# A change to a kernel

A Trainium2 kernel in raw Bass. Each change is traced through the code before it is run; then its result is given, and at the end why.

## The inputs

From the reference program:

~~~python
D_MODEL = 2048
BATCH = 1
SEQ = 256
DEPTH = 1
D_CONV = D_MODEL // 2
CONV_GROUPS = 16
CONV_WIDTH = 3
D_ATTN = D_MODEL - D_CONV
N_HEADS = 8
HEAD_DIM = D_ATTN // N_HEADS
D_MIX = D_CONV + D_ATTN
D_IN = 4 * D_CONV + 4 * D_ATTN
MOBA_BLOCK = 256
MOBA_TOPK = 3
Q_CHUNK = 64
EPS = 1e-6
CONV_WIDTH_2 = D_MODEL // 2
CONV_KERNEL = 31
SSM_WIDTH = D_MODEL // 2
SSM_GROUP = 16
SSM_GROUPS = SSM_WIDTH // SSM_GROUP
SSM_STATE = 64
N_BRANCHES = 2
IN_WIDTH = 2 * CONV_WIDTH_2 + SSM_WIDTH + N_BRANCHES * D_MODEL
PEER_HEADS = 8
PEER_KEYS = 128
PEER_EXPERTS = PEER_KEYS * PEER_KEYS
PEER_QDIM = 256
PEER_HALF = PEER_QDIM // 2
PEER_TOPK = 16
PEER_TOKEN_BLOCK = 128
RMS_EPS = 1e-6
LN_EPS = 1e-5
DT_MIN = 1e-3
DT_MAX = 1e-1
_drawn_inputs = setup_inputs
def setup_inputs(seed=0):
    out = dict(first_inputs(seed))
    for name, value in second_inputs(seed + 1).items():
        if name != "x":
            out[name + "_2"] = value
    return out
def setup_inputs(seed=0):
    import zlib
    import numpy as np
    out = dict(_drawn_inputs(seed))
    spreads = {}
    factors = {'norm_mix_2': 3.772,
     'b_gate_2': 26.162,
     'conv_b_dw_2': 13.373,
     'conv_ln_g_2': 13.105,
     'conv_ln_b_2': 24.348,
     'ssm_a_re_2': 64.0,
     'ssm_a_im_2': 19.653,
     'ssm_log_dt_2': 20.602,
     'ssm_b_re_2': 31.662,
     'ssm_b_im_2': 31.44,
     'ssm_c_re_2': 32.6,
     'ssm_c_im_2': 30.749,
     'norm_final_2': 20.167,
     'norm_ffn_2': 13.841}
    for name, (base, spread) in spreads.items():
        noise = np.random.default_rng([zlib.crc32(name.encode()), seed]).standard_normal(out[name].shape)
        drawn = base * np.exp(spread * noise) if base else spread * noise
        out[name] = __import__('jax').numpy.asarray(drawn.astype(out[name].dtype))
    for name, factor in factors.items():
        out[name] = (out[name] * factor).astype(out[name].dtype)
    return out
~~~

## The kernel

This version passes the check below. Parts that the changes do not touch are left out, as marked.

~~~python
from contextlib import ExitStack, contextmanager
import concourse.bass as bass
import concourse.mybir as mybir
F32 = mybir.dt.float32
F32R = mybir.dt.float32r
I32 = mybir.dt.int32
U32 = mybir.dt.uint32
ALU = mybir.AluOpType
ACT = mybir.ActivationFunctionType
AX_X = mybir.AxisListType.X
P = 128
T = 256
TT = T // P
D = 2048
KD = D // P
HALF = D // 2
KH = HALF // P
# ... lines 18 to 20 left out
LN_EPS = 1e-5
GROUPS, STATE, GCH = 64, 64, 16
PAIRS = GROUPS // 2
HPAIRS = PAIRS // 2
CHUNK = 16
# ... lines 26 to 41 stand in the diff
    return (EARLY_ROWS + s - EARLY_PICKS) % ROWS
SEQ = [(0, g) for g in range(EARLY_PICKS)]
for _g in range(TT * PICKS):
    SEQ += [(0, _g + EARLY_PICKS)] * (_g + EARLY_PICKS < TT * PICKS) + [(1, _g)]
# ... lines 46 to 52 stand in the diff
HEAD_ROWS = [range(PEER_K * n, PEER_K * n + PEER_K) for n in range(TT * PEER_H)]
SLAB = 2048
NSLAB = 4
NHIGH = 2
PSLOTS = 2
# ... lines 58 to 65 left out
TILE_WQ = TILE_OUT2 + 16
TILES = TILE_WQ + 16
# ... lines 68 to 75 left out
SPLIT_TILES = [*range(TILE_IN + PLAIN, TILE_IN2), *range(TILE_IN2 + SPLIT_AT, TILE_IN2 + SPLIT_AT + 4), *range(TILE_GATE, TILE_CV),
               *range(TILE_VG + 1, TILE_OUT2, 2), *range(TILE_OUT2, TILE_WQ)]
# ... lines 78 to 105 left out
class Chain:
    def __init__(self, eng, sem):
        self.eng, self.sem, self.n, self.base = eng, sem, 0, 0
    def step(self, ins):
        ins.then_inc(self.sem, 1)
        self.n += 1
    def wait(self, but=0):
        self.eng.wait_ge(self.sem, self.base + (self.n - but))
    def do(self, ins):
        self.step(ins)
        self.wait()
    @contextmanager
    def loop(self, start, end, steps):
        before = self.n
# ... lines 120 to 124 left out
def build(nc, d):
    ctx = ExitStack()
    with ctx:
        def sb(name, shape, dt=F32):
            return ctx.enter_context(nc.sbuf_tensor(name, shape, dt))
        def sem(name):
            return ctx.enter_context(nc.semaphore(name))
# ... lines 132 to 136 left out
        opnd = sb("operand", [P, 2, KD, T])
# ... lines 138 to 145 left out
        small = sb("small", [P, 64])
        ps = ctx.enter_context(nc.psum_tensor("ps", [P, 8, 512], F32))
# ... lines 148 to 151 left out
        slots_f = slots[:, :, :].rearrange("p a b -> p (a b)")
# ... lines 153 to 161 left out
        def slot(s, n=1):
            if isinstance(s, int):
                return slots_f[:, s * T:(s + n) * T]
            return slots_f[:, bass.ds(s * T, n * T)]
        sdev, rstd = norm_ws[:, 0:512], norm_ws[:, 512:1024]
        sq_acc = norm_ws[:, 256:512]
# ... lines 168 to 174 stand in the diff
        att_vtok = work[:, 768:1024].rearrange("p (a b) -> p a b", a=2)
        att_s, att_p, att_pt = work[:, 1024:1408], work[:, 1408:1792], work[:, 1792:2176]
        b_nat = work[:, 2176:3200].rearrange("p (c r h) -> p c r h", c=2, r=PAIRS)
        mask = work[:, 3200:3584]
        b_diag = work[:, 4096:6144].rearrange("p (c r h) -> p c r h", c=2, r=PAIRS)
        xs = work[:, :].rearrange("p (j c r k) -> p j c r k", j=CHUNK, c=2, r=HPAIRS)
        h_tok = work[:, 0:4096].rearrange("p (a b) -> p a b", a=TT)
        y_tok = work[:, 4096:8192].rearrange("p (a b) -> p a b", a=TT)
        ssm_raw = slots_f[:, 56 * T:56 * T + 3 * PAIRS].rearrange("p (a b) -> p a b", a=3)
        ssm_tmp = slots_f[:, 58 * T:58 * T + 10 * PAIRS].rearrange("p (a b) -> p a b", a=10)
        x_sq = work[:, 0:4 * T].rearrange("p (a b) -> p a b", a=4)
        bt = slots_f[:, 56 * T:64 * T].rearrange("p (c a b) -> p c a b", c=2, a=KH)
# ... lines 187 to 192 stand in the diff
        tk = slots_f[:, TOPK0 * T:64 * T]
        tk_s, tk_if = tk[:, 0:256], tk[:, 256:512]
        tk_iu = tk[:, 512:768].bitcast(U32)
        tk_cand, tk_best = tk[:, 768:1024], tk[:, 1024:1152]
        tk_pos, tk_hi, tk_lo = (tk[:, 1152 + 128 * n:1280 + 128 * n].bitcast(U32) for n in range(3))
# ... lines 198 to 201 left out
        zero_row = tk[:, 3088:3600]
        onehot = norm_ws[:, :]
        rows_a = op_a.rearrange("p a b -> p (a b)")
        rows_b = op_b.rearrange("p a b -> p (a b)")
        rows = [rows_high[:, n, :] for n in range(2)] + [r[:, n * D:(n + 1) * D] for r in (rows_a, rows_b) for n in range(2)] \
            + [slots_f[:, 5 * D:6 * D]] + [w_raw[:, n, :] for n in range(NSLAB)] + [slots_f[:, n * D:(n + 1) * D] for n in (0, 1, 3, 4)]
        ps_p = ps[:, 0:PSLOTS, 0:T]
        ps_w = ps[:, 0:PSLOTS, :].rearrange("p a (c t) -> p a c t", c=2)
        ps_m = ps[:, 2:4, :]
        ps_n, ps_s, ps_pt, ps_o = ps[:, 4, :], ps[:, 5, 0:384], ps[:, 6, 0:384], ps[:, 7, 0:T]
        ps_v = ps[:, 0:4, :]
        ps_bu = [ps[:, bank, :] for bank in (4, 5, 6, 7)]
        ps_x = ps[:, 4:6, :]
        x_in = [sem(f"x_in{g}") for g in range(4)]
        raw_landed = [sem(f"raw_landed{b}") for b in range(NSLAB)]
        params_in, ssm_in, b_in, c_in, subk_in, gain_in = (sem(n) for n in ("params_in", "ssm_in", "b_in", "c_in", "subk_in", "gain_in"))
        consts_ready, mask_ready, c_signed = sem("consts_ready"), sem("mask_ready"), sem("c_signed")
        consts_set, mask_set = sem("consts_set"), sem("mask_set")
        eps_ready = sem("eps_ready")
        x_paired, x_squared = sem("x_paired"), sem("x_squared")
        gained, x_turned, x_out = sem("gained"), sem("x_turned"), sem("x_out")
        proj_done, proj_freed = sem("proj_done"), sem("proj_freed")
        w_high_ready, w_low_ready = sem("w_high_ready"), sem("w_low_ready")
        o_high_ready, o_low_ready = sem("o_high_ready"), sem("o_low_ready")
        misc_done, misc_freed = sem("misc_done"), sem("misc_freed")
        bu_done, bu_freed, cy_done, skip_ready = sem("bu_done"), sem("bu_freed"), sem("cy_done"), sem("skip_ready")
        squared, sq_summed, acc_summed = sem("squared"), sem("sq_summed"), sem("acc_summed")
        rooted, rstd_ready, h_scaled = sem("rooted"), sem("rstd_ready"), sem("h_scaled")
        dve_step = sem("dve_step")
        bdiag_ready, powers_ready = sem("bdiag_ready"), sem("powers_ready")
        head_squared, head_summed, qk_ready, v_copied, v_turned, v_ready = (
            sem(n) for n in ("head_squared", "head_summed", "qk_ready", "v_copied", "v_turned", "v_ready"))
        scores_done, nmax_ready, exp_ready, probs_ready, probs_turned, pt_ready, out_done, out_ready = (
            sem(n) for n in ("scores_done", "nmax_ready", "exp_ready", "probs_ready", "probs_turned", "pt_ready",
                             "out_done", "out_ready"))
        half_read, zc_silu = sem("half_read"), sem("zc_silu")
        za_silu, yconv_raw, y_final = sem("za_silu"), sem("yconv_raw"), sem("y_final")
        scanned, z_ready, conv_done, centred, ln_scaled, conv_act = (
# ... lines 240 to 252 stand in the diff
        M_TOK, M_S = list(range(M_B + 4, M_B + 8)), []
        def tokens_after(n):
            return (12, 13) if n == 3 else (14, 15) if n == 5 else ()
        for n in range(16):
            for u in tokens_after(n):
# ... lines 258 to 262 left out
        def _(sp):
            for g in range(4):
                sp.dma_start(x_t[:, 4 * g:4 * g + 4, :], d["x"][:, 4 * g:4 * g + 4, :]).then_inc(x_in[g], 16)
            w_in, w_out, w_in2, w_val, w_gate, w_cv, w_out2, w_q = (d[n] for n in (
                "w_in", "w_out", "w_in_2", "ssm_w_val_2", "ssm_w_gate_2", "conv_w_out_2", "w_out_2", "peer_w_q_2"))
            def load(w, slab, last_tile):
                at = len(slab_ends)
                if at >= NSLAB:
                    sp.wait_ge(proj_done, slab_ends[at - NSLAB])
                sp.dma_start(w_raw[:, at % NSLAB, :], w[slab]).then_inc(raw_landed[at % NSLAB], 16)
                slab_ends.append(last_tile)
            slab_ends = []
            for t in range(32):
                if t == NSLAB:
                    sp.dma_start(b_nat, d["ssm_b"]).then_inc(b_in, 16)
                load(w_in, 4 * KH + t, TILE_IN + t + 1)
            for part in (0, 2, 1, 3):
                for t in range(KH):
                    load(w_in, part * KH + t, TILE_IN + len(slab_ends) + 1)
            for t in range(16):
                load(w_out, t, TILE_OUT + t + 1)
                if t == 8:
                    sp.wait_ge(y_final, 1 + KH)
                    sp.dma_start(ct, d["ssm_c"]).then_inc(c_in, 16)
            for t, (kind, n) in enumerate(BRANCH):
                load(w_in2, BRANCH_SLAB[kind] + n, TILE_IN2 + t + 1)
            for t in range(32):
                load(w_in2, 3 * KH + t, TILE_GATE + t + 1)
            for j in range(8):
                load(w_cv, j, TILE_CV + 2 * j + 2)
            for u in range(8):
                for m, w in enumerate((w_val, w_gate)):
                    load(w, u, TILE_VG + 4 * u + 2 * m + 2)
            for t in range(4):
                load(w_out2, t, TILE_OUT2 + t + 1)
            sp.wait_ge(merged, KD)
# ... lines 299 to 314 stand in the diff
            nc.gpsimd.memset(ones[:, :], 1.0).then_inc(consts_ready, 1)
            pool.wait_ge(consts_set, 1)
            nc.gpsimd.affine_select(out=ident[:, :], in_=ident[:, :], compare_op=ALU.not_equal, fill=1.0, base=0,
                                    pattern=[[-1, P]], channel_multiplier=1).then_inc(consts_ready, 1)
            nc.gpsimd.memset(mask, 0.0).then_inc(mask_set, 1)
# ... lines 320 to 326 left out
                           allow_small_or_imprecise_dtypes=True).then_inc(zero_ready, 1)
            nc.gpsimd.memset(zero_row, 0.0).then_inc(zero_ready, 1)
            part_of = {first * PEER_K: n + 1 for n, (first, last) in enumerate(HEAD_PARTS)} | {PICKS: len(HEAD_PARTS) + 1}
            tables = d["peer_u_2"][0], d["peer_v_2"][0]
# ... lines 331 to 345 stand in the diff
        @block.tensor
        def _(pe):
            slabs = []
            def tile(tile0, t, operand, order=None, ready=None, between=None):
# ... lines 350 to 365 stand in the diff
                mm.then_inc(proj_done, 1)
            def split_product(i, sub=0, kts=KD, order=None, ready=None, place=lambda k: k):
                per = SLAB // kts // P
                t = split_tile(i) - (per - 1) + sub
                if sub == 0:
                    slabs.append(t)
                at = split_slab(i) % NSLAB
                high, low = (w.rearrange("p (k n) -> p k n", k=kts)[:, :, sub * P:(sub + 1) * P]
                             for w in (w_high[:, i % NHIGH, :], w_low[:, at, :]))
                out = ps_p[:, (t - TILE_IN) % PSLOTS, :]
                order = list(range(kts)) if order is None else order
                pe.wait_ge(w_high_ready, i + 1)
                pe.wait_ge(proj_freed, t + 1)
                for k in order:
                    if ready is not None:
                        pe.wait_ge(o_low_ready, ready(k))
                    nc.tensor.matmul(out, high[:, k, :], o_high[:, place(k), :], start=(k == order[0]), stop=False)
                    nc.tensor.matmul(out, high[:, k, :], o_low[:, place(k), :], start=False, stop=False)
                pe.wait_ge(w_low_ready, i + 1)
                for k in order:
                    mm = nc.tensor.matmul(out, low[:, k, :], o_high[:, place(k), :], start=False, stop=(k == order[-1]))
                mm.then_inc(proj_done, 1)
            def wide_product(i, order=None, ready=None, place=lambda k: k):
# ... lines 389 to 391 left out
                low = w_low[:, split_slab(i) % NSLAB, :].rearrange("p (k n) -> p k n", k=KD)
                out = ps_w[:, t % PSLOTS]
                order = list(range(KD)) if order is None else order
# ... lines 395 to 401 left out
                for k in order:
                    mm = nc.tensor.matmul(out[:, 1, :], low[:, k, :], o_high[:, place(k), :], start=False, stop=(k == order[-1]))
                mm.then_inc(proj_done, 1)
# ... lines 405 to 410 left out
            def sum_square(n, count, q0, r):
# ... lines 412 to 414 left out
                nc.tensor.matmul(ps_n[:, 0:T], ones[:, :], sq[:, n % SQ, :], start=(n == 0),
                                 stop=(n == count - 1), skip_group_check=True).then_inc(sq_summed, 1)
            def sum_residual(q0, r):
                pe.wait_ge(rooted, r - 1)
                pe.wait_ge(sq_summed, q0 + KD)
                nc.tensor.matmul(ps_n[:, 0:T], ones[:, :], sq_acc, start=True, stop=True, skip_group_check=True).then_inc(acc_summed, 1)
            pe.wait_ge(consts_ready, 2)
            keep_clock(10)
            for n in [*range(0, 8, 2), *range(8, KD)]:
# ... lines 424 to 429 left out
                nc.tensor.matmul(ps_n[:, 0:T], ones[:, :], sq[:, n % SQ, :] if n < 12 else x_sq[:, n - 12, :], start=(n == 0),
                                 stop=(n == KD - 1), skip_group_check=True).then_inc(sq_summed, 2 if n < 8 else 1)
# ... lines 432 to 484 left out
            def ssm_inputs(a):
                pe.wait_ge(proj_freed, freed(TILE_IN2 + BRANCH.index(("ssm", a)) + 1))
                if a == 4:
                    pe.wait_ge(z_ready, 4)
                for c in range(2):
                    for j in range(4):
                        if c == 0 and a > 0:
                            pe.wait_ge(bu_freed, 4 * (a - 1) + j + 1)
                        mm = nc.tensor.matmul(ps_bu[j][:, c * T:(c + 1) * T], bt[32 * j:32 * j + 32, c, a, :],
                                              slot(SSM0 + a)[32 * j:32 * j + 32, :], start=True, stop=True)
                mm.then_inc(bu_done, 1)
            def ssm_outputs(half):
                pe.wait_ge(scanned, half + 1)
                pe.wait_ge(c_signed, 1)
                for n in range(4):
# ... lines 500 to 503 left out
                    for c in range(2):
                        for j in range(4):
                            mm = nc.tensor.matmul(ps_bu[n][32 * j:32 * j + 32, 0:T].rearrange("p (j k) -> p j k", j=CHUNK), ct[:, c, a, 32 * j:32 * j + 32],
                                                  xs[:, :, c, 4 * n + j, :], start=False, stop=(c == 1), skip_group_check=True)
                    mm.then_inc(cy_done, 1)
# ... lines 509 to 519 left out
            for t in range(32):
# ... lines 521 to 526 left out
                elif t == LN_MEAN:
# ... lines 528 to 530 left out
                    for n in range(KH):
                        mm = nc.tensor.matmul(ps_n[:, 0:T], ones[:, :], slot(CONV0 + n), start=(n == 0), stop=(n == KH - 1))
                    mm.then_inc(centred, 1)
# ... lines 534 to 550 left out
            def sum_tokens():
                pe.wait_ge(rooted, 14)
                pe.wait_ge(sq_summed, 56 + KD)
                for t in range(TT):
                    mm = nc.tensor.matmul(ps_n[:, 8 * t:8 * t + 8], sq_acc[:, t * P:(t + 1) * P], ones[:, 0:8], start=True, stop=True)
                mm.then_inc(acc_summed, 1)
            def score(bank, h, t):
                for c in range(2):
                    mm = nc.tensor.matmul(bank[:, (2 * t + c) * P:(2 * t + c + 1) * P],
                                          slot(2 * h + c)[:, t * P:(t + 1) * P], subt[:, 2 * h + c, :], start=True, stop=True)
                return mm
            def head_scores(h):
                pe.wait_ge(proj_freed, freed(TILE_WQ + 2 * h + 2))
# ... lines 564 to 567 left out
            def first_head(t, n):
                cols = slice(t * P, (t + 1) * P)
                at = (SLAB_WQ + n) % NSLAB
                if t == 0:
                    pe.wait_ge(raw_landed[at], 16 * ((SLAB_WQ + n) // NSLAB + 1))
                    slabs.append(TILE_WQ + n)
                    pe.wait_ge(proj_freed, TILE_WQ + n + 1)
                w = w_raw[:, at, :].rearrange("p (k n) -> p k n", k=KD)
                for k in range(KD):
                    if n == t == 0:
                        pe.wait_ge(gained, 2 * KD + k + 1)
                    mm = nc.tensor.matmul(ps_p[:, n % PSLOTS, cols], w[:, k, :], gained_q[:, k, cols], start=(k == 0), stop=(k == KD - 1))
                mm.then_inc(first_done if t == 0 else proj_done, 1)
# ... lines 581 to 605 left out
            for n in range(1, 16):
                if n > 1:
                    tile(TILE_WQ, n, gained_q)
                for u in tokens_after(n):
                    tokens(u)
                if n in SCORE_AFTER:
                    head_scores(SCORE_AFTER.index(n))
            pe.wait_ge(zero_ready, 2)
            pe.wait_ge(misc_freed, M_S[-1] + 1)
            for t in range(TT):
                if t > 0:
                    pe.wait_ge(v_read, t)
                for c in range(4):
                    nc.tensor.matmul(ps_v[:, c, :], zero_row[:, 0:P], zero_row, start=True, stop=False, skip_group_check=True)
                for n, g in enumerate(V_ON_PE):
                    if g // PICKS != t:
                        continue
                    if g == RESIDUAL_AT:
                        for u in range(8):
                            residual_tokens(u)
                    s = AT[1, g]
# ... lines 627 to 640 stand in the diff
                return nc.scalar.activation(dst, src, ACT.Copy)
            act.dma_start(params, d["params"]).then_inc(params_in, 16)
            act.dma_start(ssm_raw, d["ssm_rates"]).then_inc(ssm_in, 16)
            act.wait_ge(eps_ready, 2)
            def split_high(i):
                s = split_slab(i)
                act.wait_ge(raw_landed[s % NSLAB], 16 * (s // NSLAB + 1))
                if i >= NHIGH:
                    act.wait_ge(proj_done, split_tile(i - NHIGH) + 1)
                act_copy(w_high[:, i % NHIGH, :], w_raw[:, s % NSLAB, :]).then_inc(w_high_ready, 1)
            def square(n, q0, src):
                if q0 + n >= SQ:
                    act.wait_ge(sq_summed, q0 if n < SQ else q0 + n - SQ + 1)
                nc.scalar.activation(sq[:, n % SQ, :], src, ACT.Square).then_inc(squared, 1)
# ... lines 655 to 659 left out
            def half_out(t):
                act.wait_ge(proj_done, TILE_IN + t + 1)
                act_copy(slot(t), ps_w[:, t % PSLOTS, 0, :]).then_inc(half_read, 1)
            def read_out(tile0, n, dst, func=ACT.Copy, **kw):
                act.wait_ge(proj_done, tile0 + (n + 1))
                return nc.scalar.activation(dst, ps_p[:, n % PSLOTS, :], func, **kw).then_inc(proj_freed, 1)
            nc.scalar.activation(small[:, 52:53], eps_c, ACT.Square)
            for n in range(12):
# ... lines 668 to 671 left out
                nc.scalar.activation(sq[:, n % SQ, :], x_t[:, n, :], ACT.Square).then_inc(squared, 1 if n < 11 else 5)
# ... lines 673 to 684 left out
            def head_inputs(head):
                act.wait_ge(sq_summed, KD)
                nc.scalar.activation(sq[:, 0, :], slot(head + Q0), ACT.Square).then_inc(head_squared, 1)
                nc.scalar.activation(sq[:, 1, :], slot(head + K0), ACT.Square).then_inc(head_squared, 1)
                act_copy(att_v, slot(head + V0)).then_inc(v_copied, 1)
            def one_head(head):
# ... lines 691 to 698 left out
                for j, (lo, hi) in enumerate(((0, P), (P, 3 * P))):
                    act.wait_ge(nmax_ready, head + 1)
                    nc.scalar.activation(att_p[:, lo:hi], att_s[:, lo:hi], ACT.Exp, bias=att_nmax[:, j:j + 1],
                                         scale=HEAD_DIM ** -0.5, accum_out=att_sum[:, j:j + 1]).then_inc(exp_ready, 1)
# ... lines 703 to 743 left out
            for k in range(KD):
                if k == 0:
                    act.wait_ge(proj_done, TILE_OUT)
# ... lines 747 to 755 left out
            def out_squares(tile0, split0, q0, c0, gained_t, beside=None):
                for n in range(KD):
# ... lines 758 to 761 left out
                    act.wait_ge(proj_freed, freed(tile0 + n + 1))
# ... lines 763 to 814 left out
            for t in range(32):
# ... lines 816 to 824 left out
                elif t == LN_MEAN:
                    act.wait_ge(centred, 1)
                    nc.scalar.activation(sdev[:, 0:T], ps_n[:, 0:T], ACT.Copy, scale=1.0 / HALF).then_inc(rooted, 1)
                elif t == LN_SQUARE:
                    act.wait_ge(centred, 2)
                    for k in range(KH):
                        nc.scalar.activation(slot(LNSQ0 + k), slot(CONV0 + k), ACT.Square).then_inc(squared, 1)
# ... lines 832 to 863 left out
            act.wait_ge(proj_done, TILE_OUT2)
# ... lines 865 to 886 left out
            def residual_out(u):
                if u == 0:
                    act.wait_ge(picks_ready, len(HEAD_PARTS) + 1)
                act.wait_ge(x_turned, u + 1)
                act_copy(y_tok[:, u // 4, 512 * (u % 4):512 * (u % 4) + 512], ps_x[:, u % 2, :]).then_inc(x_out, 1)
            def softmax_exp(part):
                t, first, last = SOFTMAX_PARTS[part]
                cols = slice(t * P + first * PEER_K, t * P + last * PEER_K)
                act.wait_ge(best_ready, part + 1)
                nc.scalar.activation(gates[:, cols], gates[:, cols], ACT.Exp).then_inc(best_exp, 1)
            def head_gelu(head):
                cols = slice(HEAD_ROWS[head][0], HEAD_ROWS[head][-1] + 1)
                act.wait_ge(dots_ready, head + 1)
                nc.scalar.activation(pick_w[:, cols], dots[:, cols], ACT.Gelu_apprx_tanh).then_inc(gelu_ready, 1)
            for n in range(2):
                act.wait_ge(first_done, n + 1)
                act_copy(slot(n)[:, 0:P], ps_p[:, n, 0:P]).then_inc(first_out, 1)
# ... lines 904 to 908 left out
            for n in range(16):
                if n < 2:
                    act.wait_ge(proj_done, TILE_WQ + n + 1)
                    act_copy(slot(n)[:, P:T], ps_p[:, n, P:T]).then_inc(proj_freed, 1)
                else:
                    read_out(TILE_WQ, n, slot(n))
                for u in tokens_after(n):
                    tokens_out(u)
                if n in SCORE_AFTER:
# ... lines 918 to 935 stand in the diff
                for n, g in enumerate(V_ON_PE):
                    if g in picked:
                        if n >= 16:
# ... lines 939 to 947 stand in the diff
                elif head == PEER_H:
                    out_root(0)
            out_root(1)
        @block.vector
        def _(dve):
# ... lines 953 to 956 left out
            v.memset(ps_p, 0.0).then_inc(proj_freed, PSLOTS)
# ... lines 958 to 974 left out
            def sum_out(t):
                if t < PLAIN:
                    dve.wait_ge(proj_done, TILE_IN + t + 1)
                    v.tensor_tensor(slot(t), rstd[:, 0:T], ps_p[:, t % PSLOTS, :], ALU.mult).then_inc(proj_freed, 1)
                else:
                    dve.wait_ge(half_read, t - PLAIN + 1)
                    v.tensor_tensor(slot(t), slot(t), ps_w[:, t % PSLOTS, 1, :], ALU.add).then_inc(proj_freed, 1)
# ... lines 982 to 984 left out
            def split_low(i):
                s = split_slab(i)
                dve.wait_ge(w_high_ready, i + 1)
                v.tensor_tensor(w_low[:, s % NSLAB, :], w_raw[:, s % NSLAB, :], w_high[:, i % NHIGH, :], ALU.subtract).then_inc(w_low_ready, 1)
# ... lines 989 to 992 left out
            def scale_residual(r, c0, operand, first=None):
                invert_root(r)
                for k in range(KD):
                    if k == 10 and first is not None:
                        dve.wait_ge(proj_done, first + 1)
                        v.tensor_tensor(slot(0), rstd[:, 0:T], ps_p[:, 0, :], ALU.mult).then_inc(proj_freed, 1)
# ... lines 999 to 1119 left out
            for c, (p, q, op) in enumerate(((f_re, f_im, ALU.subtract), (f_im, f_re, ALU.add))):
# ... lines 1121 to 1123 left out
                for s in range(2):
                    half = slice(s * STATE, (s + 1) * STATE)
                    own.step(v.tensor_tensor(b_diag[half, c, :, s * GCH:(s + 1) * GCH], pw3[half], pw4[half], op))
                own.wait()
            v.tensor_copy(small[:, 40:41], small[:, 0:1]).then_inc(bdiag_ready, 1)
            for i in range(LAM_AFTER + 6, 25):
                input_tile(i)
            def conv_tap(tap):
                lag = 2 - tap
                for n in range(KH):
# ... lines 1134 to 1137 left out
                    else:
                        ins = v.scalar_tensor_tensor(out=y[:, lag:T], in0=u[:, 0:T - lag], scalar=w, in1=y[:, lag:T],
# ... lines 1140 to 1212 left out
            def add_residual(tile0, split0, q0):
                for n in range(KD + 2):
                    if n < KD:
                        dve.wait_ge(proj_done, tile0 + n + 1)
                        own.do(v.tensor_tensor(x_t[:, n, :], x_t[:, n, :], ps_w[:, n % PSLOTS, 0, :], ALU.add))
                        v.tensor_tensor(x_t[:, n, :], x_t[:, n, :], ps_w[:, n % PSLOTS, 1, :], ALU.add).then_inc(proj_freed, 1)
# ... lines 1219 to 1236 left out
            def scan(half):
                dve.wait_ge(bu_freed, 16 * (half + 1))
                pairs = slice(HPAIRS * half, HPAIRS * half + HPAIRS)
                def rotate(here, source, j, width):
                    by_re, by_im = (prod[n][:, 0:2 * HPAIRS * width].rearrange("p (c r k) -> p c r k", c=2, r=HPAIRS) for n in range(2))
                    part = lambda c: source[:, c].unsqueeze(1).broadcast_to([P, 2, HPAIRS, width])
# ... lines 1243 to 1254 left out
                last = xs[:, CHUNK - 1]
# ... lines 1256 to 1263 left out
                v.tensor_copy(small[:, 41 + half:42 + half], small[:, 0:1]).then_inc(scanned, 1)
            def conv(first, count, low, lags):
                for n in range(first, first + count):
                    dve.wait_ge(proj_freed, freed(TILE_IN2 + BRANCH.index(("sig", n)) + 1))
# ... lines 1268 to 1281 left out
            def centre():
# ... lines 1283 to 1285 left out
                v.tensor_copy(small[:, 46:47], small[:, 0:1]).then_inc(centred, 1)
                v.tensor_copy(small[:, 47:48], small[:, 0:1]).then_inc(rstd_ready, 1)
# ... lines 1288 to 1325 left out
            v.tensor_copy(small[:, 43:44], small[:, 0:1]).then_inc(conv_done, 1)
# ... lines 1327 to 1346 left out
            v.reciprocal(token_rs, token_sd.rearrange("p (t c) -> p t c", t=TT)[:, :, 0]).then_inc(rstd_ready, 1)
# ... lines 1348 to 1361 left out
            def head_picks(t, h):
                if t == h == 0:
                    dve.wait_ge(first_keys, 1)
                else:
                    dve.wait_ge(misc_freed, M_S[h] + 1)
                own.wait()
                two = range(2)
                best16([key_s[:, t, 2 * h + c, :] for c in two], [tk_s[:, (2 * h + c) * 16:(2 * h + c + 1) * 16] for c in two],
                       [tk_iu[:, (2 * h + c) * 16:(2 * h + c + 1) * 16] for c in two])
                own.do(v.tensor_tensor(tk_cand.rearrange("p (a b) -> p a b", a=16),
                                       s4[:, h, 0, :].unsqueeze(2).broadcast_to([P, 16, 16]),
                                       s4[:, h, 1, :].unsqueeze(1).broadcast_to([P, 16, 16]), ALU.add))
                best16([tk_cand], [tk_best[:, h * 16:(h + 1) * 16]], [tk_pos[:, h * 16:(h + 1) * 16]])
            def experts(t, first, last):
                own.wait()
                dve.wait_ge(zero_ready, 1)
                n, at = (last - first) * PEER_K, slice(first * PEER_K, last * PEER_K)
                keys = slice(first * 2 * PEER_K, last * 2 * PEER_K)
                own.step(v.tensor_scalar(tk_hi[:, at], tk_pos[:, at], 4, None, ALU.logical_shift_right))
                own.step(v.tensor_scalar(tk_lo[:, at], tk_pos[:, at], 15, None, ALU.bitwise_and))
                own.do(v.tensor_copy(tk_if[:, keys], tk_iu[:, keys]))
                own.step(v.tensor_copy(tk_hif[:, at], tk_hi[:, at]))
                own.do(v.tensor_copy(tk_lof[:, at], tk_lo[:, at]))
                i4 = tk_if[:, keys].rearrange("p (h c k) -> p h c k", h=last - first, c=2)
                hot = onehot[:, 0:n * 16].rearrange("p (n a) -> p n a", a=16)
                hot4 = onehot[:, 0:n * 16].rearrange("p (h k a) -> p h k a", h=last - first, k=PEER_K)
                for c, (pos, e) in enumerate(((tk_hif, tk_e1), (tk_lof, tk_e2))):
                    own.do(v.tensor_tensor(hot, pos[:, at].unsqueeze(2).broadcast_to([P, n, 16]),
                                           iota16.unsqueeze(1).broadcast_to([P, n, 16]), ALU.is_equal))
                    own.do(v.tensor_tensor(hot4, hot4, i4[:, :, c, :].unsqueeze(2).broadcast_to([P, last - first, PEER_K, 16]), ALU.mult))
                    own.do(v.tensor_reduce(e[:, at], hot, AX_X, ALU.add))
                ids = picks[:, t * P + first * PEER_K:t * P + last * PEER_K]
                ins = v.scalar_tensor_tensor(out=ids, in0=tk_e1[:, at], scalar=float(KEYS), in1=tk_e2[:, at], op0=ALU.mult, op1=ALU.add)
                ins.then_inc(picks_ready, 1)
            def less_best(part):
                t, first, last = SOFTMAX_PARTS[part]
                g = gates[:, t * P + first * PEER_K:t * P + last * PEER_K].rearrange("p (h k) -> p h k", h=last - first)
                best = tk_best[:, first * PEER_K:last * PEER_K].rearrange("p (h k) -> p h k", h=last - first)
                own.wait()
                v.tensor_tensor(g, best, best[:, :, 0:1].broadcast_to([P, last - first, PEER_K]), ALU.subtract).then_inc(best_ready, 1)
            def softmax(part):
                t, first, last = SOFTMAX_PARTS[part]
                g = gates[:, t * P + first * PEER_K:t * P + last * PEER_K].rearrange("p (h k) -> p h k", h=last - first)
                dve.wait_ge(best_exp, part + 1)
                own.do(v.tensor_reduce(head_sum[:, first:last], g, AX_X, ALU.add))
                own.do(v.reciprocal(head_rs[:, first:last], head_sum[:, first:last]))
                own.do(v.tensor_tensor(g, g, head_rs[:, first:last].unsqueeze(2).broadcast_to([P, last - first, PEER_K]), ALU.mult))
            def dot_row(g):
# ... lines 1410 to 1412 left out
                v.scalar_tensor_tensor(out=rows[b], in0=rows[b], scalar=1.0, in1=h_tok[:, g // PICKS, :], op0=ALU.mult,
                                       op1=ALU.mult, accum_out=dots[:, g:g + 1]).then_inc(row_free[b], 1)
            def head_dots(head):
                for s in {ROW[AT[0, g]]: AT[0, g] for g in HEAD_ROWS[head]}.values():
                    dve.wait_ge(row_free[ROW[s]], USES[s] + 1)
                v.tensor_copy(small[:, 48:49], small[:, 0:1]).then_inc(dots_ready, 1)
            def weigh(head):
                dve.wait_ge(gelu_ready, head + 1)
                cols = slice(HEAD_ROWS[head][0], HEAD_ROWS[head][-1] + 1)
                v.tensor_tensor(pick_w[:, cols], pick_w[:, cols], gates[:, cols], ALU.mult).then_inc(w_ready, 1)
            def add_row(g):
                s = AT[1, g]
                b, t = ROW[s], g // PICKS
                dve.wait_ge(gathered[b], 16 * (USES[s] + 1))
                v.scalar_tensor_tensor(out=y_tok[:, t, :], in0=rows[b], scalar=pick_w[:, g:g + 1], in1=y_tok[:, t, :],
# ... lines 1428 to 1447 stand in the diff
                for g in range(first, last):
                    dot_row(g)
                    if g % PEER_K == PEER_K - 1:
                        head_dots(g // PEER_K)
            head_picks(0, 0)
            experts(0, 0, 1)
            dve.wait_ge(misc_freed, M_TOK[3] + 1)
            row_dots(0, 3)
# ... lines 1456 to 1503 stand in the diff
_IN_SLABS = ("w_in", "w_out", "w_in_2", "conv_w_out_2", "ssm_w_val_2", "ssm_w_gate_2", "w_out_2", "peer_w_q_2")
def in_slabs(w):
    kts = w.shape[0] // P
    n = SLAB // kts
    return w.reshape(kts, P, w.shape[1] // n, n).transpose(2, 1, 0, 3).reshape(-1, P, SLAB)
def by_partition(a):
    return a.reshape(-1, P).T
def turned(inputs, np):
# ... lines 1512 to 1524 left out
    for n, name in enumerate(("ssm_c_re_2", "ssm_c_im_2")):
        part = inputs[name][0].reshape(KH, KH, GCH, STATE)
        for g in range(KH):
            c[STATE * (g % 2):STATE * (g % 2) + STATE, n, :, GCH * g:GCH * g + GCH] = part[:, g].transpose(2, 0, 1)
# ... lines 1529 to 1546 left out
~~~

## The check

Each version is built for the chip and then run in the instruction-level simulator with its race detector on. The run must end, and the outputs must be finite and agree with the reference within bounds. A version can fail by a data race, a semaphore race, a deadlock, NaN or inf, wrong values, a read of memory that it has not written, or a refusal by the build. The simulator fills memory that was never written with NaN and refuses most reads of bytes that still belong to an earlier tile. The race detector takes semaphore waits and drains, with what follows from them, as order. Queue order serves between TensorE's matmuls and transposes, except in the row-tile case below; on another engine it does not order a compute instruction's write after an earlier compute instruction's read, whatever the distance. It also counts as data races, when nothing orders them, two engines on one PSUM bank and 32-partition quadrant, reads included; two matmuls from different row tiles of one tiling mode into one bank and quadrant; and two Pool instructions in which different Q7 cores both read or both write the same 16 partitions, the cores being counted from each operand's start partition. A wait on an engine's compute instruction covers its earlier compute instructions. Most reads of SBUF or PSUM bytes last written under another tensor's name are refused, padding included.

## Change 1, to the kernel above

~~~diff
--- before.py
+++ after.py
@@ -26,16 +26,14 @@
 CHUNKS = T // CHUNK
 TAPS2 = 31
 PEER_H, PEER_K, KEYS = 8, 16, 128
-HEAD_PARTS = ((0, 1), (1, 2), (2, 4), (4, 8))
+HEAD_PARTS = ((0, 1), (1, 2), (2, 3), (3, 5), (5, 8))
 SCORE_AFTER = [1, 4, 6, 8, 10, 12, 14, 15]
 PICKS = PEER_H * PEER_K
 EARLY_ROWS, MORE_ROWS = 7, 8
 ROWS = EARLY_ROWS + MORE_ROWS
-EARLY_PICKS = 4 * EARLY_ROWS
+EARLY_PICKS = 32
+PRELOADED = (4, 5, 6)
 SLAB_WQ = 64 + 16 + 56 + 16 + 8 + 16
-UNPACED = 3
-def slab_before(s):
-    return min(6 + (s - UNPACED) // 2, 15)
 def row_of(s):
     if s < EARLY_PICKS:
         return s % EARLY_ROWS
@@ -46,7 +44,7 @@
 AT = {row: s for s, row in enumerate(SEQ)}
 ROW = [row_of(s) for s in range(len(SEQ))]
 USES = [ROW[:s].count(ROW[s]) for s in range(len(SEQ))]
-V_ON_DVE = list(range(TT * PICKS - EARLY_PICKS + 1, TT * PICKS, 2))
+V_ON_DVE = list(range(TT * PICKS - EARLY_PICKS, TT * PICKS, 2))
 V_ON_PE = [g for g in range(TT * PICKS) if g not in V_ON_DVE]
 SOFTMAX_PARTS = [(0, 0, 2), (0, 2, 4), (0, 4, 8), (1, 0, 8)]
 RESIDUAL_AT = 6 * PEER_K
@@ -168,7 +166,7 @@
         sq = norm_ws[:, 1024:2048].rearrange("p (a b) -> p a b", a=SQ)
         eps_c, ln_eps_c = small[:, 0:1], small[:, 1:2]
         att_nmax, att_max, att_sum, att_rsum = small[:, 2:4], small[:, 4:6], small[:, 6:8], small[:, 8:10]
-        out_ss, out_sd, out_rs = small[:, 10:12], small[:, 12:14], small[:, 14:16]
+        out_parts, out_ss, out_sd, out_rs = small[:, 54:58], small[:, 10:12], small[:, 12:14], small[:, 14:16]
         token_sd, token_rs = scan_ws[:, 0:16], small[:, 60:62]
         head_max, head_sum, head_rs = small[:, 16:24], small[:, 24:32], small[:, 32:40]
         att_qk, att_v = work[:, 0:512], work[:, 512:768]
@@ -187,6 +185,8 @@
         ct = slots_f[:, 48 * T:56 * T].rearrange("p (c a b) -> p c a b", c=2, a=KH)
         subt = slots_f[:, SUBT0 * T:(SUBT0 + 8) * T].rearrange("p (a b) -> p a b", a=16)
         key_f = work[:, 4096:8192]
+        w_q_early = [slots_f[:, n * T:(n + 8) * T].rearrange("p (k n) -> p k n", k=KD) for n in (40, 8)]
+        w_q_last = key_f.rearrange("p (t a n) -> p t a n", t=TT, n=P)[:, :, KH:KD, :]
         key_s = key_f.rearrange("p (t a b) -> p t a b", t=TT, a=16)
         diag = slots_f[:, SUBT0 * T:(SUBT0 + 8) * T].rearrange("p (a b) -> p a b", a=16)
         gain_b = x_f[:, 2048:4096]
@@ -240,13 +240,14 @@
             sem(n) for n in ("scanned", "z_ready", "conv_done", "centred", "ln_scaled", "conv_act"))
         val_gated, merged = sem("val_gated"), sem("merged")
         first_done, first_out, first_scored, first_keys = (sem(n) for n in ("first_done", "first_out", "first_scored", "first_keys"))
+        q_landed = [sem(f"q_landed{n}") for n in range(len(PRELOADED))]
         picks_ready, best_ready, best_exp, dots_ready, gelu_ready, w_ready, diag_ready = (
             sem(n) for n in ("picks_ready", "best_ready", "best_exp", "dots_ready", "gelu_ready", "w_ready", "diag_ready"))
         zero_ready = sem("zero_ready")
         gathered = [sem(f"gathered{n}") for n in range(ROWS)]
         row_free = [sem(f"row_free{n}") for n in range(ROWS)]
-        v_summed, v_read, y_ready, out_squared, out_rooted, normed, stored = (
-            sem(n) for n in ("v_summed", "v_read", "y_ready", "out_squared", "out_rooted", "normed", "stored"))
+        v_summed, v_read, y_ready, out_squared, out_added, out_rooted, normed, stored = (
+            sem(n) for n in ("v_summed", "v_read", "y_ready", "out_squared", "out_added", "out_rooted", "normed", "stored"))
         def freed(n):
             return n + PSLOTS
         M_B = 0
@@ -299,16 +300,24 @@
             sp.dma_start(subt, d["peer_sub_keys_2"]).then_inc(subk_in, 16)
             for t in range(4, 16):
                 load(w_out2, t, TILE_OUT2 + t + 1)
+                if t in (8, 10, 12):
+                    n = (t - 8) // 2
+                    slab = w_q[PRELOADED[n]].rearrange("p (k n) -> p k n", k=KD)
+                    if n < len(w_q_early):
+                        sp.dma_start(w_q_early[n], slab).then_inc(q_landed[n], 16)
+                    else:
+                        sp.dma_start(w_q_last, slab.rearrange("p (t a) n -> p t a n", t=TT)).then_inc(q_landed[n], 16)
             for t in range(16):
-                load(w_q, t, TILE_WQ + t + 1)
+                if t not in PRELOADED:
+                    load(w_q, t, TILE_WQ + t + 1)
             sp.wait_ge(x_turned, 8)
             sp.dma_start(gain_b, d["norm_final_2"].partition_broadcast(P)).then_inc(gain_in, 16)
             for t in range(TT):
-                for half in range(2):
-                    cols = slice(half * HALF, (half + 1) * HALF)
-                    sp.wait_ge(normed, 2 * t + half + 1)
+                for part in range(4):
+                    cols = slice(part * 512, (part + 1) * 512)
+                    sp.wait_ge(normed, 4 * t + part + 1)
                     sp.dma_start(d["out"][0, t * P:(t + 1) * P, cols], y_tok[:, t, cols]).then_inc(stored, 16)
-            sp.wait_ge(stored, 16 * 2 * TT)
+            sp.wait_ge(stored, 16 * 4 * TT)
         @block.gpsimd
         def _(pool):
             nc.gpsimd.memset(ident[:, :], 0.0).then_inc(consts_set, 1)
@@ -331,15 +340,14 @@
             for s, (v, g) in enumerate(SEQ):
                 if v == 0 and g in part_of:
                     pool.wait_ge(picks_ready, part_of[g])
-                if UNPACED <= s < EARLY_PICKS:
-                    slab = SLAB_WQ + slab_before(s)
-                    pool.wait_ge(raw_landed[slab % NSLAB], 16 * (slab // NSLAB + 1))
                 if s == EARLY_PICKS:
                     pool.wait_ge(proj_done, TILES)
                     pool.wait_ge(misc_done, M_S[-1] + 1)
                 b = ROW[s]
                 if USES[s] > 0:
                     pool.wait_ge(row_free[b], USES[s])
+                elif b == EARLY_ROWS - 1:
+                    pool.wait_ge(proj_done, TILE_WQ + PRELOADED[0] + 1)
                 nc.gpsimd.indirect_dma_start(
                     rows[b], None, tables[v], bass.IndirectOffsetOnAxis(ap=picks[:, g:g + 1], axis=0),
                 ).then_inc(gathered[b], 16)
@@ -350,16 +358,25 @@
                 kts = operand.shape[1]
                 per = SLAB // kts // P
                 n = t % per
-                if n == 0:
+                early = PRELOADED.index(t) if tile0 == TILE_WQ and t in PRELOADED else None
+                if early is not None:
+                    pe.wait_ge(q_landed[early], 16)
+                elif n == 0:
                     pe.wait_ge(raw_landed[len(slabs) % NSLAB], 16 * (len(slabs) // NSLAB + 1))
                     slabs.append(tile0 + t)
                 w = w_raw[:, (len(slabs) - 1) % NSLAB, :].rearrange("p (k n) -> p k n", k=kts)[:, :, n * P:(n + 1) * P]
+                if early is None:
+                    w = [w[:, k, :] for k in range(kts)]
+                elif early < len(w_q_early):
+                    w = [w_q_early[early][:, k, :] for k in range(kts)]
+                else:
+                    w = [w_q_last[:, k // KH, k % KH, :] for k in range(kts)]
                 pe.wait_ge(proj_freed, tile0 + t + 1)
                 order = list(range(kts)) if order is None else order
                 for k in order:
                     if ready is not None:
                         pe.wait_ge(*ready(k))
-                    mm = nc.tensor.matmul(ps_p[:, t % PSLOTS, :], w[:, k, :], operand[:, k, :], start=(k == order[0]),
+                    mm = nc.tensor.matmul(ps_p[:, t % PSLOTS, :], w[k], operand[:, k, :], start=(k == order[0]),
                                           stop=(k == order[-1]))
                     if between is not None and k == 7:
                         between()
@@ -627,14 +644,18 @@
                     b = ROW[s]
                     pe.wait_ge(diag_ready, n + 1)
                     pe.wait_ge(gathered[b], 16 * (USES[s] + 1))
+                    last = g == V_ON_PE[-1]
                     for c in range(4):
                         mm = nc.tensor.matmul(ps_v[:, c, :], diag[:, n % 16, :], rows[b][:, c * 512:(c + 1) * 512],
-                                              start=False, stop=False, skip_group_check=True)
-                    mm.then_inc(row_free[b], 1)
-                for c in range(4):
-                    mm = nc.tensor.matmul(ps_v[:, c, 0:8], zero_row[:, 0:P], zero_row[:, 0:8], start=False, stop=True,
-                                          skip_group_check=True)
-                mm.then_inc(v_summed, 1)
+                                              start=False, stop=last, skip_group_check=True)
+                        if last:
+                            mm.then_inc(v_summed, 1)
+                    if not last:
+                        mm.then_inc(row_free[b], 1)
+                if t < TT - 1:
+                    for c in range(4):
+                        nc.tensor.matmul(ps_v[:, c, 0:8], zero_row[:, 0:P], zero_row[:, 0:8], start=False, stop=True,
+                                         skip_group_check=True).then_inc(v_summed, 1)
         @block.scalar
         def _(act):
             def act_copy(dst, src):
@@ -918,18 +939,22 @@
                     scores_out(SCORE_AFTER.index(n))
                 if n == 9:
                     softmax_exp(0)
-                elif n == 14:
+                elif n == 13:
                     head_gelu(0)
             def out_root(t):
                 nc.scalar.activation(small[:, 52:53], eps_c, ACT.Sqrt)
-                act.wait_ge(y_ready, t + 1)
-                nc.scalar.activation(onehot, y_tok[:, t, :], ACT.Square, accum_out=out_ss[:, t:t + 1]).then_inc(out_squared, 1)
-                act.wait_ge(out_squared, t + 1)
+                for c in range(4):
+                    act.wait_ge(y_ready, 4 * t + c + 1)
+                    nc.scalar.activation(onehot[:, c * 512:(c + 1) * 512], y_tok[:, t, c * 512:(c + 1) * 512], ACT.Square,
+                                         accum_out=out_parts[:, c:c + 1]).then_inc(out_squared, 1)
+                act.wait_ge(out_added, t + 1)
                 nc.scalar.activation(out_sd[:, t:t + 1], out_ss[:, t:t + 1], ACT.Sqrt, bias=eps_c, scale=1.0 / D).then_inc(out_rooted, 1)
             for head, picked in enumerate(HEAD_ROWS):
                 if head > 0:
                     head_gelu(head)
                 act.wait_ge(w_ready, head + 1)
+                if head == 1:
+                    softmax_exp(1)
                 if picked[0] == RESIDUAL_AT:
                     for u in range(8):
                         residual_out(u)
@@ -939,9 +964,7 @@
                             last = AT[1, V_ON_PE[n - 16]]
                             act.wait_ge(row_free[ROW[last]], USES[last] + 1)
                         nc.scalar.activation(diag[:, n % 16, :], ident[:, :], ACT.Copy, scale=pick_w[:, g:g + 1]).then_inc(diag_ready, 1)
-                if head == 0:
-                    softmax_exp(1)
-                elif head == 2:
+                if head == 2:
                     softmax_exp(2)
                 elif head == PEER_H - 2:
                     softmax_exp(3)
@@ -1428,20 +1451,26 @@
                                        op0=ALU.mult, op1=ALU.add).then_inc(row_free[b], 1)
                 dve.wait_ge(row_free[b], USES[s] + 1)
             def add_sums(t):
-                dve.wait_ge(v_summed, t + 1)
                 if t == 0:
                     dve.wait_ge(x_out, 8)
-                own.do(v.tensor_tensor(y_tok[:, t, :].rearrange("p (c n) -> p c n", c=4), y_tok[:, t, :].rearrange("p (c n) -> p c n", c=4),
-                                       ps_v, ALU.add))
-                v.tensor_copy(small[:, 49:50], small[:, 0:1]).then_inc(v_read, 1)
-            def sums_ready():
-                v.tensor_copy(small[:, 50:51], small[:, 0:1]).then_inc(y_ready, 1)
+                for c in range(4):
+                    cols = slice(c * 512, (c + 1) * 512)
+                    dve.wait_ge(v_summed, 4 * t + c + 1)
+                    v.tensor_tensor(y_tok[:, t, cols], y_tok[:, t, cols], ps_v[:, c, :], ALU.add).then_inc(y_ready, 1)
+                dve.wait_ge(y_ready, 4 * t + 4)
+                if t == 0:
+                    v.tensor_copy(small[:, 49:50], small[:, 0:1]).then_inc(v_read, 1)
+            def add_squares(t):
+                dve.wait_ge(out_squared, 4 * t + 4)
+                v.tensor_reduce(out_ss[:, t:t + 1], out_parts, AX_X, ALU.add).then_inc(out_added, 1)
             def finish(t):
+                if t == 1:
+                    add_squares(t)
                 dve.wait_ge(out_rooted, t + 1)
                 own.do(v.reciprocal(out_rs[:, t:t + 1], out_sd[:, t:t + 1]))
                 dve.wait_ge(gain_in, 16)
-                for half in range(2):
-                    cols = slice(half * HALF, (half + 1) * HALF)
+                for part in range(4):
+                    cols = slice(part * 512, (part + 1) * 512)
                     v.scalar_tensor_tensor(out=y_tok[:, t, cols], in0=y_tok[:, t, cols], scalar=out_rs[:, t:t + 1],
                                            in1=gain_b[:, cols], op0=ALU.mult, op1=ALU.mult).then_inc(normed, 1)
             def row_dots(first, last):
@@ -1456,48 +1485,53 @@
             head_picks(0, 1)
             experts(0, 1, 2)
             less_best(0)
-            row_dots(3, 20)
+            row_dots(3, 19)
             softmax(0)
-            row_dots(20, 23)
             head_picks(0, 2)
-            head_picks(0, 3)
-            experts(0, 2, 4)
-            less_best(1)
-            row_dots(23, EARLY_PICKS)
+            experts(0, 2, 3)
+            row_dots(19, 26)
             weigh(0)
+            row_dots(26, EARLY_PICKS)
             for g in range(EARLY_PICKS, TT * PICKS):
                 row_dots(g, g + 1)
                 if g % PEER_K == 3 and g > 2 * PEER_K:
                     weigh(g // PEER_K - 1)
-                if g == EARLY_PICKS + 5:
+                if g == 34:
+                    head_picks(0, 3)
+                elif g == 38:
+                    head_picks(0, 4)
+                elif g == 42:
+                    experts(0, 3, 5)
+                    less_best(1)
+                elif g in (46, 50, 54):
+                    head_picks(0, 5 + (g - 46) // 4)
+                elif g == 49:
                     softmax(1)
-                elif g in (37, 41, 45, 49):
-                    head_picks(0, 4 + (g - 37) // 4)
-                elif g == 53:
-                    experts(0, 4, 8)
+                elif g == 58:
+                    experts(0, 5, 8)
                     less_best(2)
-                elif g == 69:
+                elif g == 77:
                     softmax(2)
-                elif g in range(58, 106, 6):
-                    head_picks(1, (g - 58) // 6)
-                elif g == 104:
+                elif g in range(62, 110, 6):
+                    head_picks(1, (g - 62) // 6)
+                elif g == 108:
                     experts(1, 0, PEER_H)
                 elif g == 112:
                     less_best(3)
                 elif g == 136:
                     softmax(3)
-                elif g == PICKS + EARLY_PICKS + 1:
+                elif g == PICKS + EARLY_PICKS:
                     add_sums(0)
-                    sums_ready()
-                elif g == PICKS + EARLY_PICKS + 12:
+                elif g == PICKS + EARLY_PICKS + 2:
+                    add_squares(0)
+                elif g == PICKS + EARLY_PICKS + 13:
                     finish(0)
             for g in V_ON_DVE:
-                if g == HEAD_ROWS[-1][0] - 7:
+                if g == HEAD_ROWS[-1][0] - 8:
                     weigh(TT * PEER_H - 1)
                     dve.wait_ge(w_ready, TT * PEER_H)
                 add_row(g)
             add_sums(1)
-            sums_ready()
             finish(1)
 _DIRECT = ["w_in", "w_out", "w_in_2", "conv_w_out_2", "ssm_w_val_2", "ssm_w_gate_2", "w_out_2", "peer_w_q_2", "peer_u_2", "peer_v_2",
            "norm_final_2"]
~~~

### Trace

**Step 1. Hunks in order.**
- Constants: `HEAD_PARTS` goes from four parts to five; `EARLY_PICKS` 28→32; `PRELOADED=(4,5,6)`; pacing is removed. `V_ON_DVE` becomes 224,226..254.
- `out_parts` = small 54:58.
- `w_q_early` = slots 40–47 and 8–15; `w_q_last` = the upper eight planes of each t in `key_f`.
- New semaphores: `q_landed` ×3, `out_added`.
- SP: three preloads during w_out2, skipped loads, output stored in quarters.
- Pool: pacing wait dropped; row 6 waits on `proj_done`.
- PE `tile`: early operands. V sums: `v_summed` per bank.
- ACT: gelu(0) at n=13, `out_root` in quarters, `softmax_exp(1)` moved.
- DVE: `add_sums`, `add_squares`, `finish`, and the pick schedule.

**Step 2. Slab numbering.** Does skipping three loads desynchronise PE? SP numbers a load by `len(slab_ends)`. SLAB_WQ = 176, so w_q 0–3 take 176–179 and t=7 takes 180. PE appends 176 and 177 in `first_head`, then tiles 2 and 3. Tiles 4–6 do not append, so tile 7 sees `len(slabs)`=180. They agree. Load 180 waits for the end of slab 176, `TILE_WQ+1`, which is correct.

**Step 3. Preload shapes.** An early block is 8·256=2048 columns, viewed as 16×128. `key_f` is 4096 = 2·16·128; `[:, :, 8:16]` gives [P,2,8,128]. The source splits (t a) the same way, and PE reads `k // KH, k % KH`. The tile has kts=16, per=1, n=0, so each `w[k]` is [128,128].

**Step 4. Who else owns those bytes?** `rows[6]` is `slots_f[:, 5*D:6*D]`, which is slots 40–47, the same as `w_q_early[0]`. At s=6 USES is 0 and b=6, so Pool waits for `TILE_WQ+5`, after tile 4. Later uses wait on `row_free`. Slots 8–15 are row 12, used only after `proj_done, TILES`, and they are `slot(8)`..`slot(15)`, written after tile 8 or later; tile 5 has read by then. `w_q_last` covers key planes 8–15, heads 4–7; head 4 is scored after n=10, past tile 6. On the earlier side, SP has waited for `merged, KD`, and the t=8 load waits for w_out2 tile 4. The slot constants and `gained_q` are in left-out lines; nothing printed places them on these slots.

**Step 5. Did the removed pacing protect memory?** It waited for a slab to land, not for a read to end. Rows 0–5 are gated by `picks_ready`, which follows scores that PE makes after the w_out2 products. No printed reader is exposed.

**Step 6. Pick parts.** part_of = {0:1, 16:2, 32:3, 48:4, 80:5, 128:6}. DVE calls experts for heads 0, 1, 2, then 3–4 at g=42, 5–7 at 58, and t=1 at 108. Pool needs count 4 at u48, 5 at u80, 6 at u128. All come earlier. Head picks 3 to 7 run at 34, 38, 46, 50, 54, each before its experts call. `residual_out` waits for 6, and six increments exist.

**Step 7. Startup cycle?** Row 6 waits for tile 4. DVE needs row 6 only in `row_dots(3, 19)`, after head 1's scores, which follow n=4. ACT at n=9 needs `best_ready` 1, given before those dots; at n=13 it needs `dots_ready` 1, given at dot 15. softmax(0) needs n=9 and weigh(0) needs n=13. PE needs none of these beyond ACT's frees. No cycle.

**Step 8. Steady state.** SEQ places u(g+32) before v(g), so after dot G all v up to G−33 have been issued. weigh(h) follows dot 16h+19, giving v ≤16h−14. gelu(h) needs the diagonals of h−1, which wait for v ≤16h−17. It holds with three to spare. For h=1, the head 0 diagonals do not wait.
ACT at head 1: `w_ready` 2 comes at g=35, `best_ready` 2 at g=42, `softmax(1)` at 49. Dots to 42 need v ≤9, served by head 0 diagonals. weigh(2) at 51 follows softmax(1); weigh(4) at 83 follows softmax(2) at 77; weigh(8) at 147 follows 136.

**Step 9. The t=0 sum.** Can `add_sums(0)` at g=160 wait for a row that Pool has not issued? u160 precedes v128, so v127 is issued. Its diagonal needs weigh(7) at 131. PE closes banks 0–3, `v_summed` 1..4; DVE reads bank c while PE is on a later bank, so no bank is shared. `v_read` follows `y_ready` 4, and only then does PE restart the banks.
ACT reaches `out_root(0)` after head 8's diagonals, which need `w_ready` 9 (g=147) and v ≤127. It squares, then waits for `out_added`; DVE supplies that at g=162, before weigh(9) at 163 needs gelu(9). The order is tight but holds; finish(0) at 173 follows.

**Step 10. Tail.** v224 onward has no u between. DVE adds 224..230, and weigh(15) comes at 232, which is in the list. v230 reuses the row of v219, which PE consumes with a head 13 diagonal. gelu(15) needs head 14's eight odd diagonals, which wait for v ≤215. The last PE row is 255: four matmuls with `stop=last` raise `v_summed` to 8. Its missing `row_free` has no waiter, since no later row follows. At head 15, `V_ON_PE[n-16]` is 216..223.

**Step 11. Quarter squares.** `out_parts` columns are written by four activations; `tensor_reduce` waits for `out_squared` 4t+4 and writes `out_ss`, which ACT reads after `out_added`. At t=1, rewriting `out_parts` and `onehot` follows ACT's own wait for `out_added` 1, so the earlier read and writes are covered. `add_squares(1)` runs inside finish(1), with ACT free to square on `y_ready` 5..8. Columns 54:58 appear in no other printed line; left-out uses cannot be checked.

**Step 12. Same-engine order on DVE.** `add_sums(1)` reads y_tok after each `add_row` waits on its `row_free`. finish overwrites y_tok after `out_rooted`, which follows the squares, and after `y_ready` 4t+4. pick_w of head 14 is covered by the later `head_dots` waits. tk_best is rewritten at g=62 after several own waits issued past `less_best(2)`. Stores: `normed` reaches 8 and `stored` 128; both match.

**Step 13. Weighing.** No fault was found. The riskiest access is the preload into slots 40–47, shared with row 6; it is closed by `pool.wait_ge(proj_done, TILE_WQ + PRELOADED[0] + 1)`. The remaining doubt is the left-out slot map and small columns. The forecast is a pass.

Verdict before the run: it passes the check (chance of passing: 84 in 100).

### Result

The version passed the check. It also gave the right result on a Trainium2 chip.

## Why change 1 passed

A near version deadlocked:

~~~text
DeadlockException: Deadlock detected!
simulate(): machine quiescent with 36 timeline(s) still parked — deadlock:
  core 0 I-10958: parked on SemWait { wait: SyncWait { sync_type: semaphore, id: 189, ant_name: Some("gathered1"), wait_mode: sem_ge_imm, wait_value: Some(384), wait_reg: None }, receive_overhead_ns: 29 }
  core 0 I-13344: parked on SemWait { wait: SyncWait { sync_type: semaphore, id: 222, ant_name: Some("out_added"), wait_mode: sem_ge_imm, wait_value: Some(1), wait_reg: None }, receive_overhead_ns: 8 }
[cut]
~~~

From that version to this one:

~~~diff
--- before.py
+++ after.py
@@ -1521,7 +1521,7 @@
                 elif g == 136:
                     softmax(3)
-                elif g == PICKS + EARLY_PICKS + 1:
+                elif g == PICKS + EARLY_PICKS:
                     add_sums(0)
-                elif g == PICKS + EARLY_PICKS + 5:
+                elif g == PICKS + EARLY_PICKS + 2:
                     add_squares(0)
                 elif g == PICKS + EARLY_PICKS + 13:
~~~

The easiest place to break is the handshake around `out_root(0)`. ACT runs it after head 8's diagonals and stops at `act.wait_ge(out_added, t + 1)`; only then does it reach `head_gelu(9)`. DVE supplies `out_added` in `add_squares(0)`, yet its own `weigh(9)` at g = 163 waits for `gelu_ready` 10. So `add_squares(0)` must come before g = 163 in DVE's program.

Here `elif g == PICKS + EARLY_PICKS + 2` places it at 162. `add_sums(0)` at 160 has already raised `y_ready` to 4, so ACT can square.

The near version had `+ 5`, that is 165. DVE stops at 163 waiting for gelu, and ACT waits for `out_added` 1: the message prints that wait.

The other printed wait, `gathered1` at 384, is the row's 24th gather. By the code it is v139, which reuses the row of u164, a dot DVE cannot reach. The waiting engine is likely PE; the message does not name it.

The rule comes from the code: each engine's stream waits in order. Moving `add_sums(0)` from 161 to 160 alone would leave the cycle (not run).

The trace in hindsight. Step 9 decided it: it put `out_added` "at g=162, before weigh(9) at 163 needs gelu(9)", which is exactly the order the near version broke. Step 13 then names the slots 40–47 preload as riskiest; the near run shows the `out_added` order is at least as sharp. The result settles the doubts of steps 4, 11 and 13 over the left-out slot map and small columns: no conflict was met in the simulator, and the chip's result was right. Steps 4 and 11 rested on left-out lines and said so.

To carry over. When work is split into a new cross-engine round trip inside two interleaved schedules, check that the answering instruction stands in its engine's program before that engine's next wait on the asker.
